# A change to a kernel

A Trainium2 kernel in Tile for eight cores. Each change is traced through the code before it is run; then its result is given, and at the end why.

## The inputs

From the reference program:

~~~python
D_MODEL = 1024
BATCH = 1
SEQ = 512
DEPTH = 2
GRID_W = 64
CTX_LEN = 256
N_HEADS = 8
QK_NOPE = 64
QK_ROPE = 32
V_DIM = 64
Q_LORA = 256
KV_LORA = 128
ROPE_BASE = 10000.0
Q_BLOCK = 128
SGU_DIM = 256
SGU_HEADS = 4
CHUNK = 128
POOL_DIM = 256
POOL_WINDOWS = (2, 4, 8, 16)
N_POOL = len(POOL_WINDOWS)
POOL_GDIM = POOL_DIM // N_POOL
FOURIER_DIM = 256
FOURIER_HEADS = 4
ATTN_DIM = N_HEADS * V_DIM
MIX_DIM = ATTN_DIM + SGU_DIM + POOL_DIM + FOURIER_DIM
OFF_Q = 0
OFF_KV = OFF_Q + Q_LORA
OFF_KR = OFF_KV + KV_LORA
OFF_SGU = OFF_KR + QK_ROPE
OFF_POOL = OFF_SGU + 2 * SGU_DIM
OFF_FOURIER = OFF_POOL + POOL_DIM
IN_DIM = OFF_FOURIER + FOURIER_DIM
D_FF = ((8 * D_MODEL + 3 * 256 - 1) // (3 * 256)) * 256
LN_EPS = 1e-6
DEEPNORM_ALPHA = (2.0 * DEPTH) ** 0.25
DEEPNORM_BETA = (8.0 * DEPTH) ** -0.25
kernel_name = 'hybrid_parallel_mixer_dit'
~~~

The reference program's inputs, by name, type and shape, before any split over the cores:

~~~text
x: bfloat16 [1, 512, 1024]
c: bfloat16 [1, 1024]
ctx: bfloat16 [1, 256, 1024]
c_ctx: bfloat16 [1024]
w_mod: bfloat16 [2, 1024, 6144]
b_mod: bfloat16 [2, 6144]
w_in: bfloat16 [2, 1024, 1440]
q_norm: bfloat16 [2, 256]
w_uq: bfloat16 [2, 256, 768]
kv_norm: bfloat16 [2, 128]
w_uk: bfloat16 [2, 128, 512]
w_uv: bfloat16 [2, 128, 512]
sgu_ln_g: bfloat16 [2, 256]
sgu_ln_b: bfloat16 [2, 256]
w_spatial: bfloat16 [2, 4, 128, 128]
b_spatial: bfloat16 [2, 4, 128]
w_pool: bfloat16 [2, 4, 64, 64]
pool_scale: bfloat16 [2, 256]
w_fourier: bfloat16 [2, 256, 256]
w_out: bfloat16 [2, 1280, 1024]
ln1_g: bfloat16 [2, 1024]
ln1_b: bfloat16 [2, 1024]
w_ffn1: bfloat16 [2, 1024, 2816]
w_ffn3: bfloat16 [2, 1024, 2816]
w_ffn2: bfloat16 [2, 2816, 1024]
ln2_g: bfloat16 [2, 1024]
ln2_b: bfloat16 [2, 1024]
~~~

## The kernel

This version passes the check below. Parts that the changes do not touch are left out, as marked.

~~~python
import contextlib
import numpy as np
import concourse.bass as bass
from concourse import mybir
BF = mybir.dt.bfloat16
F16 = mybir.dt.float16
F32 = mybir.dt.float32
F32R = mybir.dt.float32r
ALU = mybir.AluOpType
ACTF = mybir.ActivationFunctionType
AX = mybir.AxisListType.X
G8 = [list(range(8))]
ALPHA = (2.0 * 2) ** 0.25
EPS = 1e-6
SCALE = 96.0 ** -0.5
YS = 16.0
CORES = ("core_a", "core_b", "hbm")
def input_shard_spec():
    return {
        "x": (None, CORES, None),
        "ctx": (None, CORES, None),
        "w_ffn1": (None, None, CORES),
        "w_ffn3": (None, None, CORES),
        "w_ffn2": (None, CORES, None),
    }
def _rope_tables():
# ... lines 27 to 31 left out
    for a in range(2):
        for b in range(2):
            r = slice(a * 16 + b * 8, a * 16 + b * 8 + 8)
            cos[r] = np.cos(ang[a]).T
            sin[r] = np.sin(ang[a]).T * (1 if b else -1)
    tab = np.zeros((8, 32, 2, 96), np.float32)
    tab[:, :, 0, 64:] = 1.0
    for c in range(8):
        tab[c, :, 0, :64] = cos[:, c * 64:c * 64 + 64]
        tab[c, :, 1, :64] = sin[:, c * 64:c * 64 + 64]
    return tab
def _dft(n):
    k = np.outer(np.arange(n), np.arange(n)) % n
    a = 2 * np.pi * k / n
    return np.cos(a), np.sin(a)
def _fourier_tables():
    tab = np.zeros((8, 96, 8, 192), np.float32)
    cx, sx = _dft(512)
    cc, sc = _dft(256)
    cx, sx, cc, sc = cx / 512 ** 0.5, -sx / 512 ** 0.5, cc / 16.0, -sc / 16.0
    for c in range(8):
        for r in range(8):
            tab[c, :64, r, 0:64] = cx[r * 64:r * 64 + 64, c * 64:c * 64 + 64]
            tab[c, :64, r, 64:128] = sx[r * 64:r * 64 + 64, c * 64:c * 64 + 64]
            tab[c, 64:, r, 128:160] = cc[r * 32:r * 32 + 32, c * 32:c * 32 + 32]
            tab[c, 64:, r, 160:192] = sc[r * 32:r * 32 + 32, c * 32:c * 32 + 32]
    return tab.astype(np.float16)
def _channel_dft():
    c, s = _dft(64)
    tab = np.zeros((128, 2, 128), np.float32)
    for h in range(2):
        q = slice(h * 64, h * 64 + 64)
        tab[q, 0, q] = c / 8
        tab[q, 1, q] = s / 8
    return tab.astype(np.float16)
def _pool_matrix(L, w):
    m = np.zeros((L, L))
    for t in range(L):
        lo, hi = max(t - w // 2, 0), min(t + w // 2, L)
        m[t, lo:hi] = 1.0 / (hi - lo)
        m[t, t] -= 1.0
    return m
def _pool_tables():
    tab = np.zeros((8, 128, 4, 96), np.float32)
    for g, w in enumerate((2, 4, 8, 16)):
        for L, n, row0, col0 in ((512, 64, 0, 0), (256, 32, 80, 64)):
            m = _pool_matrix(L, w)
            for c in range(8):
                for i in range(n + 16):
                    src = c * n - 8 + i
                    if 0 <= src < L:
                        tab[c, row0 + i, g, col0:col0 + n] = m[c * n:c * n + n, src]
    return tab.astype(np.float16)
def _group_masks():
    tab = np.zeros((8, 2, 96), np.float32)
    for r in range(8):
        cols = slice(64, 96) if r % 2 else slice(0, 64)
        if r % 4 < 2:
            tab[r, 0, cols] = -1.0 / YS
        else:
            tab[r, 1, cols] = 1.0 / YS
    return tab
def kernel(tc, ins, outs):
    nc = tc.nc
    V, S, P, T, D = nc.vector, nc.scalar, nc.gpsimd, nc.tensor, nc.sync
    ds = bass.ds
    SYNC = mybir.DependencyInfo(mybir.DependencyClass.Sync, mybir.DependencyReason.DATA)
    c_rope = nc.inline_tensor(_rope_tables(), name="c_rope")
    c_four = nc.inline_tensor(_fourier_tables(), name="c_four")
    c_cdft = nc.inline_tensor(_channel_dft(), name="c_cdft")
    c_pool = nc.inline_tensor(_pool_tables(), name="c_pool")
    c_mask = nc.inline_tensor(_group_masks(), name="c_mask")
    c_eye32 = nc.inline_tensor(np.eye(128, dtype=np.float32), name="c_eye32")
    def behind(trigger):
        return contextlib.nullcontext() if trigger is None else tc.issue_after(trigger.ins)
    def banks(i, j):
        tc.declare_no_dep(i.ins, j.ins, reason="different PSUM banks")
    queue = []
    def load(out, in_, paced=False):
        i = D.dma_start(out=out, in_=in_)
        if paced:
            if len(queue) >= 2:
                tc.add_manual_dep(i.ins, queue[-2].ins.name, SYNC, reason="paced prefetch")
            queue.append(i)
        return i
    ENG = mybir.EngineType
    with tc.manual_schedule(engines={ENG.PE, ENG.DVE, ENG.Activation, ENG.SP}), \
            tc.sbuf_pool(name="sp", bufs=1) as sp, tc.sbuf_pool(name="wp", bufs=1) as wp, \
            tc.psum_pool(name="pb", bufs=3) as pb, tc.psum_pool(name="ps", bufs=2) as pss:
        def st(shape, dt, name, **k):
            return sp.tile(shape, dt, name=name, **k)
        def big(name):
            return pb.tile([128, 2, 512], F32, name=name, tag="big")
        def small(name, shape=None, dt=F32):
            return pss.tile(shape or [128, 512], dt, name=name, tag="small")
        pid = D.partition_id()
        p2 = D.snap(pid % 2)
        p4 = D.snap(pid % 4)
        def exchange(dst, src, pat, kind, stream=None):
            with tc.collective(replica_groups=G8, shared_outs=[dst], sems=1, stream=stream) as cc:
                (r,) = cc.sems
                inc = cc.remote_dma_broadcast_einops(dst, src, remote_sem=r, **{kind: pat})
                cc.wait_inc(r, inc, acquire=[dst])
        def allgather(dst, src, pat="R p f -> S p R f", stream=None):
            exchange(dst, src, pat, "repeat", stream)
        def alltoall(dst, src, pat="R p S f -> S p R f", stream=None):
            exchange(dst, src, pat, "rearrange", stream)
        def send(cc, sem, pairs, kind, pat):
            with tc.high_priority():
                inc = sum(cc.remote_dma_broadcast_einops(d, s, remote_sem=sem, **{kind: pat}) for d, s in pairs)
            cc.wait_inc(sem, inc, acquire=[d for d, _ in pairs])
        def warm(n):
            scratch = small("warm")
            for _ in range(n):
                T.matmul(scratch[:], lhsT=eyeb[:], rhs=eyeb[:].unsqueeze(1).to_broadcast([128, 4, 128]), start=True, stop=True)
        rowsB = st([90, 128], BF, "rowsB")
        eye32 = st([128, 128], F32, "eye32")
        load(eye32[:], c_eye32[:, :])
        load(rowsB[0:8, :], ins["c"][0].rearrange("(r p) -> r p", p=128))
        load(rowsB[8:16, :], ins["c_ctx"].rearrange("(r p) -> r p", p=128))
        wmod = {}
        def load_wmod(l, ms):
            for m in ms:
                w = wp.tile([128, 8, 128], BF, name=f"wm{l}{m}", tag=f"wm{m}")
                load(w[:], ins["w_mod"][l].rearrange("(k p) (m n) -> p m k n", p=128, n=1024)[:, m, :, ds(pid * 128, 128)], paced=True)
                wmod[l, m] = w
        load_wmod(0, (0, 1))
        xin = st([96, 1024], BF, "xin", tag="xin")
        load(xin[0:64, :], ins["x"][0])
        load(xin[64:96, :], ins["ctx"][0])
        rowsA = st([96, 128], BF, "rowsA")
        load(rowsA[:], ins["b_mod"].rearrange("l (r p) -> (l r) p", p=128))
        off = {}
        o = 16
        row_loads = []
        for n, r in (("q_norm", 2), ("kv_norm", 1), ("pool_scale", 2), ("ln1_g", 8), ("ln1_b", 8), ("ln2_g", 8), ("ln2_b", 8)):
            off[n] = (o, r)
            row_loads.append((rowsB[o:o + 2 * r, :], ins[n].rearrange("l (r p) -> (l r) p", p=128)))
            o += 2 * r
        eyeb = st([128, 128], BF, "eyeb")
# ... lines 172 to 181 left out
        for t, d in ((meanr, 1024), (kvr, 128), (qrr, 256)):
            P.tensor_scalar(out=t[:], in0=onesf[:], scalar1=1.0 / d, scalar2=0.0, op0=ALU.mult, op1=ALU.add)
        dum = st([1, 8], F32, "dum")
        S.activation(dum[0:1, 0:1], onesf[0:1, 0:1], ACTF.Silu, scale=0.0)
        vecs = st([128, 186], F32, "vecs")
        def vec(n, l):
            o, r = off[n]
            return vecs[:, 96 + o + l * r:96 + o + l * r + r]
        pt = small("pt_c", [128, 16], BF)
        T.transpose(pt[:], rowsB[0:16, :], eyeb[0:16, 0:16])
        sil = st([128, 8, 2], F32, "sil")
# ... lines 193 to 195 left out
        V.tensor_tensor(out=silh[:, :, 2:4], in0=sil[:], in1=silh[:, :, 0:2], op=ALU.subtract)
        S.activation(dum[0:1, 0:1], sil[0:1, 0, 0:1], ACTF.Sqrt, scale=0.0)
        MD = {}
        def adaln(l, m0, m1):
            n = m1 - m0
            pm = small("pm")
            for j in range(n):
                for k in range(8):
                    T.matmul(pm[:, j * 4:j * 4 + 4], lhsT=wmod[l, m0 + j][:, k, :], rhs=silh[:, k, :], start=(k == 0), stop=(k == 7))
            ms = st([128, n, 2], F32, f"ms{l}{m0}")
            V.tensor_reduce(out=ms[:], in_=pm[:, 0:4 * n].rearrange("p (j h c) -> p j c h", j=n, h=2), axis=AX, op=ALU.add)
            mg = st([128, 8, n, 2], F32, f"mg{l}{m0}")
            allgather(mg[:].rearrange("p r a b -> p r (a b)"), ms[:].rearrange("p a b -> p (a b)"), stream=f"mod{m0 > 0}")
            md = st([128, 8, n, 2], F32, f"md{l}{m0}")
            for m in range(m0, m1):
                MD[l, m] = md[:, :, m - m0, :]
            def finish(eng):
                bm = vecs[:, l * 48 + m0 * 8:l * 48 + m1 * 8].rearrange("p (m k) -> p k m", k=8)
                eng.tensor_tensor(out=md[:], in0=mg[:], in1=bm.unsqueeze(3).to_broadcast([128, 8, n, 2]), op=ALU.add)
                for m in range(m0, m1):
                    if m in (1, 4):
                        eng.tensor_scalar(out=MD[l, m], in0=MD[l, m], scalar1=1.0, scalar2=0.0, op0=ALU.add, op1=ALU.add)
            return finish
        finish0 = adaln(0, 0, 2)
        GR = [(0, 0, 64), (1, 64, 96)]
# ... lines 221 to 224 left out
        X = st([128, 8, 96], F32, "X0", tag="y")
# ... lines 226 to 229 left out
        W = {}
        def load_in(l, extra=()):
            w = W[l] = {}
            src = ins["w_in"][l].rearrange("(k p) n -> p k n", p=128)
            winA = w["winA"] = wp.tile([128, 8, 416], BF, name="winA", tag="winA")
            winB = w["winB"] = wp.tile([128, 8, 1024], BF, name="winB", tag="winB")
            wuk = w["wuk"] = wp.tile([128, 512], BF, name="wuk", tag="wuk")
            wuv = w["wuv"] = wp.tile([128, 512], BF, name="wuv", tag="wuv")
            wuq = w["wuq"] = wp.tile([128, 2, 8, 128], BF, name="wuq", tag="wuq")
            wsr = w["wsr"] = wp.tile([96, 4, 128], BF, name="wsr", tag="wsr")
            bsb = w["bsb"] = wp.tile([128, 2, 96], BF, name="bsb", tag="bsb")
            lng = w["lng"] = wp.tile([96, 2, 256], BF, name="lng", tag="lng")
            wpb = w["wpb"] = wp.tile([128, 2, 128], BF, name="wpb", tag="wpb")
            wf = w["wf"] = wp.tile([128, 2, 256], BF, name="wf", tag="wf")
# ... lines 244 to 268 left out
        def prep_qk(l):
            w = W[l]
            wkr = wp.tile([128, 8, 128], BF, name="wkr", tag="wkr")
# ... lines 272 to 283 left out
        def prep_mix(l):
            w = W[l]
            pw = small("pw", [128, 4, 96], BF)
            for g in range(4):
                T.transpose(pw[:, g, :], w["wsr"][:, g, :], eyeb[0:96, 0:96])
            wsT = wp.tile([128, 4, 96], BF, name="wsT", tag="wsT")
            V.tensor_copy(wsT[:], pw[:])
            AB = wp.tile([128, 2, 2, 256], F16, name="AB", tag="AB")
            for m in range(2):
                pab = small("pab")
                for i in range(2):
                    T.matmul(pab[:, i * 256:i * 256 + 256], lhsT=cdft[:, i, :], rhs=w["wf"][:, m, :], start=True, stop=True)
                S.copy(AB[:, m], pab[:].rearrange("p (i n) -> p i n", i=2))
            w["wsT"], w["AB"] = wsT, AB
        def load_out(l):
            wom = wp.tile([128, 6, 1024], BF, name="wom", tag="wom")
            for t in range(0, 6, 2):
                load(wom[:, t:t + 2], ins["w_out"][l, 512 + t * 128:768 + t * 128, :].rearrange("(r p) n -> p r n", p=128), True)
            woa = wp.tile([64, 8, 1024], BF, name="woa", tag="woa")
            for r in range(0, 8, 4):
                load(woa[:, r:r + 4], ins["w_out"][l, r * 64:r * 64 + 256, :].rearrange("(r p) n -> p r n", p=64), True)
            W[l].update(wom=wom, woa=woa)
        def load_ffn(l):
            w13 = wp.tile([128, 2, 8, 352], BF, name="w13", tag="w13")
            for k in range(0, 8, 4):
                for i, n in enumerate(("w_ffn1", "w_ffn3")):
                    load(w13[:, i, k:k + 4], ins[n][l].rearrange("(k p) n -> p k n", p=128)[:, k:k + 4], True)
            w2 = wp.tile([128, 3, 1024], BF, name="w2", tag="w2")
            load(w2[:, 0:2], ins["w_ffn2"][l, 0:256, :].rearrange("(t p) n -> p t n", p=128), True)
            load(w2[0:96, 2], ins["w_ffn2"][l, 256:352, :], True)
            W[l].update(w13=w13, w2=w2)
# ... lines 315 to 326 left out
        VQ = st([96, 8, 192], F16, "VQ")
        P.memset(VQ[:], 0.0)
        FS = st([96, 768], F16, "FS")
        FA = st([128, 10, 768], F16, "FA")
# ... lines 331 to 335 left out
        AO = st([64, 8, 96], F16, "AO")
        AT = st([64, 8, 96], F16, "AT")
        hf = st([128, 8, 96], F32, "hf", tag="ysq")
        hh = st([128, 8, 96], F16, "hh", tag="hh")
        hl = st([128, 8, 96], F16, "hl", tag="hl")
        finish0(V)
        for c0 in (6, 0, 2, 4):
            for k in (c0, c0 + 1):
                for g, a, b in GR:
                    sc, sh = MD[0, 1][:, k, g:g + 1], MD[0, 0][:, k, g:g + 1]
                    if c0 == 6:
                        S.activation(hf[:, k, a:b], X[:, k, a:b], ACTF.Identity, scale=sc, bias=sh)
                    else:
                        V.tensor_scalar(out=hf[:, k, a:b], in0=X[:, k, a:b], scalar1=sc, scalar2=sh, op0=ALU.mult, op1=ALU.add)
        for c0 in (0, 2, 4, 6):
            S.copy(hh[:, c0:c0 + 2, :], hf[:, c0:c0 + 2, :])
            V.tensor_tensor(out=hl[:, c0:c0 + 2, :], in0=hf[:, c0:c0 + 2, :], in1=hh[:, c0:c0 + 2, :], op=ALU.subtract)
        warm(8)
        pt = small("pt_rows", [128, 90], BF)
        T.transpose(pt[:], rowsB[:], eyeb[0:90, 0:90])
        V.tensor_copy(vecs[:, 112:186], pt[:, 16:90])
        xa = st([128, 8, 96], F32, "xa0", tag="xa")
        P.tensor_scalar(out=xa[:], in0=X[:], scalar1=ALPHA, scalar2=0.0, op0=ALU.mult, op1=ALU.add)
        def coefs(l, gname, bname, lm, msc, msh):
            gb = st([128, 8, 4], F32, f"gb{gname}{l}")
            P.tensor_tensor(out=gb[:, :, 0:2], in0=MD[lm, msc], in1=b8(vec(gname, l)), op=ALU.mult)
            P.tensor_tensor(out=gb[:, :, 2:4], in0=MD[lm, msc], in1=b8(vec(bname, l)), op=ALU.mult)
            P.tensor_tensor(out=gb[:, :, 2:4], in0=gb[:, :, 2:4], in1=MD[lm, msh], op=ALU.add)
            cols = st([128, 8, 8], F16, f"cols{gname}{l}")
            P.tensor_copy(cols[:, :, 0:4], gb[:])
            P.tensor_tensor(out=cols[:, :, 4:8], in0=gb[:], in1=cols[:, :, 0:4], op=ALU.subtract)
            return gb, cols
        def gain_tile(gb, NT, tag):
            GB = st([128, 8, 96], F32, "GB" + tag, tag="GB")
            for g, a, b in GR:
                if b <= NT:
                    P.tensor_scalar(out=GB[:, :, a:b], in0=gb[:, :, g].unsqueeze(2).to_broadcast([128, 8, b - a]), scalar1=1.0 / YS, scalar2=0.0, op0=ALU.mult, op1=ALU.add)
            return GB
        alph = st([128, 2, 2, 2, 8], F32, "alph")
        for i, n in enumerate(("ln1_g", "ln1_b", "ln2_g", "ln2_b")):
            for l in range(2):
                P.tensor_scalar(out=alph[:, i // 2, i % 2, l, :], in0=vec(n, l), scalar1=ALPHA, scalar2=0.0, op0=ALU.mult, op1=ALU.add)
        PROJ = ((256, 384, 192, "winA"), (0, 128, 288, "wkr"), (0, 128, 0, "winA"), (128, 256, 96, "winA"))
        def project(pA, w, k, hh, hl, last):
            for j, (lo, hi, o0, src) in enumerate(PROJ):
                dst = pA[:, 0, o0:o0 + 96]
                for i, hp in enumerate((hh, hl)):
                    T.matmul(dst, lhsT=w[src][:, k, lo:hi], rhs=hp[:, k, :], start=(k + i + j == 0), stop=(last and i == 1), skip_group_check=True)
        pA = big("pA")
        for k in range(8):
            project(pA, W[0], k, hh, hl, k == 7)
        for l in range(2):
            NT = 96 if l == 0 else 64
            groups = GR if l == 0 else GR[:1]
            L = str(l)
            w = W[l]
            winB = w["winB"]
            VK = st([96, 8, 256], F16, "VK" + L, tag="VK")
            sq = st([128, 3, 96], F32R, "sq" + L, tag="sq")
            pA3 = pA[:, 0, 0:288].rearrange("p (a b) -> p a b", a=3)
            S.activation(sq[:], pA3, ACTF.Square)
            ropek = rope
            if l == 1:
                ropek = st([128, 2, 96], F32, "ropek")
                V.tensor_tensor(out=ropek[64:128], in0=rope[64:128], in1=rsb[64:128].unsqueeze(1).to_broadcast([64, 2, 96]), op=ALU.mult)
            krf = st([128, 3, 96], F32, "krf" + L, tag="krf")
            V.tensor_tensor(out=krf[64:96, 0, :], in0=pA[64:96, 0, 288:384], in1=ropek[64:96, 0, :], op=ALU.mult)
            V.tensor_tensor(out=krf[64:96, 1, :], in0=pA[96:128, 0, 288:384], in1=ropek[96:128, 1, :], op=ALU.mult)
            P.tensor_tensor(out=krf[64:96, 2, :], in0=krf[64:96, 0, :], in1=krf[64:96, 1, :], op=ALU.add)
            krh = st([128, 2, 96], F16, "krh" + L, tag="krh")
            P.tensor_copy(krh[64:96, 0, :], krf[64:96, 2, :])
            P.tensor_tensor(out=krh[64:96, 1, :], in0=krf[64:96, 2, :], in1=krh[64:96, 0, :], op=ALU.subtract)
            P.tensor_copy(VK[64:96, :, 0:192], krh[64:96].rearrange("p a b -> p (a b)").unsqueeze(1).to_broadcast([32, 8, 192]))
            rs = st([128, 2, 96], F32, "rs" + L, tag="rs")
            cf = st([128, 3, 96], F32, "cf" + L, tag="cf")
            ch = st([128, 2, 3, 96], F16, "ch" + L, tag="ch")
            pst = small("pst")
            T.matmul(pst[:, 0:96], lhsT=kvr[:], rhs=sq[:, 2, :], start=True, stop=True)
            for m in range(2):
                T.matmul(pst[:, 96:192], lhsT=qrr[:], rhs=sq[:, m, :], start=(m == 0), stop=(m == 1))
            pB = big("pB")
            def rowpart(i, lo, hi):
                for k in range(8):
                    T.matmul(pB[0:NT, i, 0:hi - lo], lhsT=hh[:, k, 0:NT], rhs=winB[:, k, lo:hi], start=(k == 0), stop=(l == 0 and k == 7))
                if l == 1:
                    T.matmul(pB[0:NT, i, 0:hi - lo], lhsT=R8b[:, 0:NT], rhs=GW[:, 512 + lo:512 + hi], start=False, stop=True)
            rowpart(0, 256, 512)
            pu = small("pu")
            for m in range(2):
                for k in range(8):
                    T.matmul(pu[:, m * 96:m * 96 + NT], lhsT=winB[:, k, m * 128:m * 128 + 128], rhs=hh[:, k, 0:NT], start=(k == 0), stop=(l == 0 and k == 7))
                if l == 1:
                    T.matmul(pu[:, m * 96:m * 96 + NT], lhsT=GW[:, 512 + m * 128:640 + m * 128], rhs=R8b[:, 0:NT], start=False, stop=True)
            pst2 = pst[:, 0:192].rearrange("p (a b) -> p a b", a=2)
            if l == 0:
                V.tensor_scalar(out=rs[:], in0=pst2, scalar1=EPS, scalar2=None, op0=ALU.add)
            else:
                V.tensor_tensor(out=rs[:], in0=pst2, in1=epsv[:].unsqueeze(1).to_broadcast([128, 2, 96]), op=ALU.add)
            S.activation(rs[:], rs[:], ACTF.Sqrt)
            V.reciprocal(rs[:, 0, :], rs[:, 0, :])
            V.scalar_tensor_tensor(out=cf[:, 2, :], in0=pA3[:, 2, :], scalar=vec("kv_norm", l), in1=rs[:, 0, :], op0=ALU.mult, op1=ALU.mult)
            S.copy(ch[:, 0, 2, :], cf[:, 2, :])
            V.tensor_tensor(out=ch[:, 1, 2, :], in0=cf[:, 2, :], in1=ch[:, 0, 2, :], op=ALU.subtract)
            V.reciprocal(rs[:, 1, :], rs[:, 1, :])
            for m in range(2):
                V.scalar_tensor_tensor(out=cf[:, m, :], in0=pA3[:, m, :], scalar=vec("q_norm", l)[:, m:m + 1], in1=rs[:, 1, :], op0=ALU.mult, op1=ALU.mult)
            S.copy(ch[:, 0, 0:2, :], cf[:, 0:2, :])
            V.tensor_tensor(out=ch[:, 1, 0:2, :], in0=cf[:, 0:2, :], in1=ch[:, 0, 0:2, :], op=ALU.subtract)
            ut = st([128, 2, 96], F32, "ut" + L, tag="ut")
            puv = pu[:, 0:192].rearrange("p (a b) -> p a b", a=2)[:, :, 0:NT]
            if l == 0:
                S.copy(ut[:, :, 0:NT], puv)
            else:
                V.tensor_tensor(out=ut[:, :, 0:NT], in0=puv, in1=rsb[:, 0:NT].unsqueeze(1).to_broadcast([128, 2, NT]), op=ALU.mult)
            bst = st([96, 6], F32, "bst" + L, tag="bst")
            V.bn_stats(out=bst[0:NT], in_=pB[0:NT, 0, 0:256])
            mv = st([96, 4], F32, "mv" + L, tag="mv")
            V.bn_aggr(out=mv[0:NT, 0:2], in_=bst[0:NT])
            V.tensor_scalar(out=mv[0:NT, 2:3], in0=mv[0:NT, 1:2], scalar1=EPS if l == 0 else tokc[0:NT, 1:2], scalar2=None, op0=ALU.add)
            S.activation(mv[0:NT, 3:4], mv[0:NT, 2:3], ACTF.Sqrt)
            S.activation(dum[0:1, 1:2], mv[0:1, 3:4], ACTF.Exp, scale=0.0)
            pK = big("pK")
            for s in range(8):
                for i in range(2):
                    T.matmul(pK[0:64, s // 4, (s % 4) * 96:(s % 4) * 96 + 96], lhsT=w["wuk"][:, s * 64:s * 64 + 64], rhs=ch[:, i, 2, :], start=(i == 0), stop=(i == 1))
            pV = small("pV")
            for i in range(2):
                T.matmul(pV[0:96, :], lhsT=ch[:, i, 2, :], rhs=w["wuv"][:], start=(i == 0), stop=(i == 1))
            pQ = big("pQ")
            for s in range(8):
                for k in range(2):
                    for i in range(2):
                        T.matmul(pQ[:, s // 4, (s % 4) * 96:(s % 4) * 96 + NT], lhsT=w["wuq"][:, k, s, :], rhs=ch[:, i, k, 0:NT], start=(k + i == 0), stop=(k + i == 2))
            pK4 = pK[0:64, :, 0:384].rearrange("p a (s t) -> p a s t", s=4)
            VK4 = VK[:].rearrange("p (a s) f -> p a s f", a=2)
            VQ4 = VQ[:].rearrange("p (a s) f -> p a s f", a=2)
            AK = st([96, 8, 256], F16, "AK" + L, tag="AK")
            pQ4 = pQ[:, :, 0:384].rearrange("p a (s t) -> p a s t", s=4)
            qr = st([128, 2, 8, 96], F32, "qr" + L, tag="qr")
            qf = st([128, 8, 96], F32, "qf" + L, tag="y")
            qr4 = qr[:].rearrange("p c (a s) t -> p c a s t", a=2)
            qf4 = qf[:].rearrange("p (a s) t -> p a s t", a=2)
            bc = lambda ap: ap.unsqueeze(1).to_broadcast([32, 4, NT])
            khi = [S.copy(VK4[0:64, a, :, 0:96], pK4[:, a]) for a in range(2)]
            klo = [V.tensor_tensor(out=VK4[0:64, a, :, 96:192], in0=pK4[:, a], in1=VK4[0:64, a, :, 0:96], op=ALU.subtract) for a in range(2)]
            banks(klo[0], khi[1])
            S.copy(VK[:, :, 192:256], pV[0:96, :].rearrange("p (s d) -> p s d", s=8))
            alltoall(AK[:], VK[:], stream="kv")
            qcp = [S.copy(qf4[0:64, a, :, 0:NT], pQ4[0:64, a, :, 0:NT]) for a in range(2)]
            for a in range(2):
                for c, b in ((0, 64), (1, 96)):
                    i = V.tensor_tensor(out=qr4[64:96, c, a, :, 0:NT], in0=pQ4[b:b + 32, a, :, 0:NT], in1=bc(rope[b:b + 32, c, 0:NT]), op=ALU.mult)
                    banks(i, qcp[1 - a])
                V.tensor_tensor(out=qf4[64:96, a, :, 0:NT], in0=qr4[64:96, 0, a, :, 0:NT], in1=qr4[64:96, 1, a, :, 0:NT], op=ALU.add)
                S.copy(VQ4[0:96, a, :, 0:NT], qf4[0:96, a, :, 0:NT])
            for a in range(2):
                V.tensor_tensor(out=VQ4[0:96, a, :, 96:96 + NT], in0=qf4[0:96, a, :, 0:NT], in1=VQ4[0:96, a, :, 0:NT], op=ALU.subtract)
            LQ = st([96, 2, 768], F16, "LQ" + L, tag="ysq")
            with tc.collective(replica_groups=G8, shared_outs=[LQ[:]], sems=1, stream="q") as cc:
                pairs = []
                for i in range(2):
                    pairs.append((LQ[:, i, 0:512].rearrange("p (r t) -> p r t", t=64), VQ[:, :, i * 96:i * 96 + 64]))
                    if l == 0:
                        pairs.append((LQ[:, i, 512:768].rearrange("p (r t) -> p r t", t=32), VQ[:, :, i * 96 + 64:i * 96 + 96]))
                send(cc, cc.sems[0], pairs, "rearrange", "R p S f -> S p R f")
            rowpart(1, 512, 1024)
            vn = st([96, 256], F32, "vn" + L, tag="vn")
            V.reciprocal(mv[0:NT, 3:4], mv[0:NT, 3:4])
            V.tensor_scalar(out=vn[0:NT], in0=pB[0:NT, 0, 0:256], scalar1=mv[0:NT, 0:1], scalar2=mv[0:NT, 3:4], op0=ALU.subtract, op1=ALU.mult)
            if l == 0:
                S.copy(FS[0:NT, 256:768], pB[0:NT, 1, :])
            else:
                S.activation(FS[0:NT, 256:768], pB[0:NT, 1, :], ACTF.Copy, scale=tokc[0:NT, 0:1])
            V.tensor_tensor(out=vn[0:NT], in0=vn[0:NT], in1=w["lng"][0:NT, 0, :], op=ALU.mult)
            V.tensor_tensor(out=FS[0:NT, 0:256], in0=vn[0:NT], in1=w["lng"][0:NT, 1, :], op=ALU.add)
            allgather(FA[0:NT, 1:9, :], FS[0:NT, :], stream="fpv")
            prep_mix(l)
            if l == 0:
                adaln(0, 2, 6)(P)
            gb2, cols2 = coefs(l, "ln1_g", "ln1_b", l, 4, 3)
            GB2 = gain_tile(gb2, NT, "a" + L)
            for j in range(2):
                load(sgx[j * 64:j * 64 + 64, :], FA[0:64, ds((pid // 2) * 2 + (1 + j), 1), 0:256].rearrange("p a f -> p (a f)"))
            load(plx[0:8, :], FA[56:64, ds(pid, 1), 256:512].rearrange("p a f -> p (a f)"))
            load(plx[8:72, :], FS[0:64, 256:512])
            load(plx[72:80, :], FA[0:8, ds(pid + 2, 1), 256:512].rearrange("p a f -> p (a f)"))
            if l == 0:
                load(plx[80:88, :], FA[88:96, ds(pid, 1), 256:512].rearrange("p a f -> p (a f)"))
                load(plx[88:120, :], FS[64:96, 256:512])
                load(plx[120:128, :], FA[64:72, ds(pid + 2, 1), 256:512].rearrange("p a f -> p (a f)"))
                for j in range(4):
                    load(sgc[j * 32:j * 32 + 32, :], FA[64:96, ds((pid // 4) * 4 + (1 + j), 1), 0:256].rearrange("p a f -> p (a f)"))
                load_ffn(0)
                load_wmod(1, range(6))
                load_in(1)
            mix6 = st([128, 6, 96], F16, "mix6" + L, tag="mix6")
            pfv = lambda t: t[:, 0:192].rearrange("p (a b) -> p a b", a=2)[:, :, 0:NT]
            zf = st([128, 2, 2, 96], F16, "zf" + L, tag="zf")
            def fourier1():
                pz = small("pz")
                zw = 192 if l == 0 else 128
                for m in range(2):
                    for r in range(8):
                        T.matmul(pz[:, m * 192:m * 192 + zw], lhsT=FA[0:NT, 1 + r, 512 + m * 128:640 + m * 128], rhs=four[0:NT, r, 0:zw], start=(r == 0), stop=(r == 7))
                pzv = pz[:, 0:384].rearrange("p (m z) -> p m z", m=2)
                S.copy(zf[:, :, :, 0:64], pzv[:, :, 0:128].rearrange("p m (c t) -> p m c t", c=2))
                if l == 0:
                    V.tensor_copy(zf[:, :, :, 64:96], pzv[:, :, 128:192].rearrange("p m (c t) -> p m c t", c=2))
            def gating():
                pg = small("pg")
                for g in range(4):
                    q, o = (g % 2) * 64, (g // 2) * 96
                    T.matmul(pg[q:q + 64, o:o + 64], lhsT=sgx[:, g * 64:g * 64 + 64], rhs=w["wsT"][:, g, 0:64], start=True, stop=True)
                    if l == 0:
                        T.matmul(pg[q:q + 64, o + 64:o + 96], lhsT=sgc[:, g * 64:g * 64 + 64], rhs=w["wsT"][:, g, 64:96], start=True, stop=True)
                sg = st([128, 2, 96], F32, "sg" + L, tag="sg")
                V.tensor_tensor(out=sg[:, :, 0:NT], in0=pfv(pg), in1=w["bsb"][:, :, 0:NT], op=ALU.add)
                P.tensor_tensor(out=mix6[:, 0:2, 0:NT], in0=sg[:, :, 0:NT], in1=ut[:, :, 0:NT], op=ALU.mult)
            pmx = st([128, 2, 96], F16, "pmx" + L, tag="pmx")
            def pool1():
                pp_ = small("pp_")
                for g in range(4):
                    q = (g % 2) * 64
                    T.matmul(pp_[q:q + 64, (g // 2) * 96:(g // 2) * 96 + NT], lhsT=plx[:, g * 64:g * 64 + 64], rhs=ptab[:, g, 0:NT], start=True, stop=True)
                S.copy(pmx[:, :, 0:NT], pfv(pp_))
            def fourier2():
                pf = small("pf")
                for m2 in range(2):
                    for i, (m, c) in enumerate(((0, 0), (0, 1), (1, 0), (1, 1))):
                        T.matmul(pf[:, m2 * 96:m2 * 96 + NT], lhsT=w["AB"][:, m, c, m2 * 128:m2 * 128 + 128], rhs=zf[:, m, c, 0:NT], start=(i == 0), stop=(i == 3))
                S.copy(mix6[:, 4:6, 0:NT], pfv(pf))
            def pool2():
                pw2 = small("pw2")
                for m in range(2):
                    T.matmul(pw2[:, m * 96:m * 96 + NT], lhsT=w["wpb"][:, m, :], rhs=pmx[:, m, 0:NT], start=True, stop=True)
                for m in range(2):
                    V.tensor_scalar(out=mix6[:, 2 + m, 0:NT], in0=pw2[:, m * 96:m * 96 + NT], scalar1=vec("pool_scale", l)[:, m:m + 1], scalar2=None, op0=ALU.mult)
            tiles = [(j, False) for j in range(4)] + ([(j, True) for j in range(2)] if l == 0 else [])
            state = {}
            def scores(t):
                j, ctx = tiles[t]
                ps = big("ps_s")
                pp = ((0, 0), (0, 1), (1, 0))
                nk, wd = (1, 32) if ctx else (2, 96)
                qb = (512 if ctx else 0) + j * 128
                for b in range(nk):
                    for i, (qi, ki) in enumerate(pp):
                        lq = LQ[:, qi, qb:qb + 128]
                        if ctx:
                            T.matmul(ps[:, 0, 0:256], lhsT=lq, rhs=AK[:, :, 64 + ki * 96:96 + ki * 96], start=(i == 0), stop=(i == 2))
                        else:
                            T.matmul(ps[:, b, 0:384], lhsT=lq, rhs=AK[:, 4 * b:4 * b + 4, ki * 96:ki * 96 + 96], start=(i == 0), stop=(i == 2))
                sv = ps[:, 0:1, 0:256] if ctx else ps[:, :, 0:384]
                mx = st([128, 4], F32, "mx", tag="mx", bufs=3)
                V.tensor_reduce(out=mx[:, 0:1], in_=sv, axis=mybir.AxisListType.XY, op=ALU.max)
                V.tensor_scalar(out=mx[:, 1:2], in0=mx[:, 0:1], scalar1=-SCALE, scalar2=None, op0=ALU.mult)
                pr = st([128, 8 * 96], F16, "pr", tag="pr", bufs=3)
                n = 8 * wd
                S.activation(pr[:, 0:n].rearrange("p (a b) -> p a b", a=nk), sv, ACTF.Exp, bias=mx[:, 1:2], scale=SCALE, accum_out=mx[:, 2:3])
                state[t] = (mx, pr, wd, n)
            def normalise(t):
                mx, pr, wd, n = state[t]
                V.reciprocal(mx[:, 3:4], mx[:, 2:3])
                V.tensor_scalar(out=pr[:, 0:n], in0=pr[:, 0:n], scalar1=mx[:, 3:4], scalar2=None, op0=ALU.mult)
            def turn(t):
                mx, pr, wd, n = state[t]
                pT = small("pT", [128, 8, 128], F16)
                for r in range(8):
                    T.transpose(pT[96 - wd:96, r, :], pr[:, r * wd:r * wd + wd], eyeh[:])
                pt_ = st([96, 12, 128], F16, "pt_", tag="yp", bufs=3)
                S.copy(pt_[96 - wd:96, 4:8], pT[96 - wd:96, 4:8])
                V.tensor_copy(pt_[96 - wd:96, 0:4], pT[96 - wd:96, 0:4])
                state[t] = (pt_, wd)
            def weigh(t):
                j, ctx = tiles[t]
                pt_, wd = state[t]
                po = small("po")
                for r in range(8):
                    T.matmul(po[0:64, 0:128], lhsT=AK[96 - wd:96, r, 192:256], rhs=pt_[96 - wd:96, r, :], start=(r == 0), stop=(r == 7))
                qs, q0, q1 = (slice(4 * j, 4 * j + 4), 64, 96) if ctx else (slice(2 * j, 2 * j + 2), 0, 64)
                S.copy(AO[:, qs, q0:q1], po[0:64, 0:128].rearrange("p (a b) -> p a b", b=q1 - q0))
            n = len(tiles)
            fill = {2: (fourier1,), 3: (pool1, gating), 4: (fourier2, pool2)}
            warm(8)
            scores(0)
            scores(1)
            for t in range(n + 1):
                if t < n:
                    normalise(t)
                if t + 2 < n:
                    scores(t + 2)
                if t < n:
                    turn(t)
                if t >= 1:
                    weigh(t - 1)
                for f in fill.get(t, ()):
                    f()
            S.activation(dum[0:1, 2:3], AO[0:1, 7, 63:64], ACTF.Sqrt, scale=0.0)
            alltoall(AT[:], AO[:], stream="q")
            pO = big("pO")
            for m in range(8):
                o = pO[:, m // 4, (m % 4) * 96:(m % 4) * 96 + NT]
                for t in range(6):
                    T.matmul(o, lhsT=w["wom"][:, t, m * 128:m * 128 + 128], rhs=mix6[:, t, 0:NT], start=(t == 0 and m % 4 == 0), stop=False, skip_group_check=True)
            if l == 0:
                finish1 = adaln(1, 0, 6)
            GW13 = st([8, 2, 352], F32R, "GW13" + L, tag="GW13")
            for i in range(2):
                pg8 = small("pg8")
                for k in range(8):
                    T.matmul(pg8[0:8, 0:352], lhsT=cols2[:, k, :], rhs=w["w13"][:, i, k, :], start=(k == 0), stop=(k == 7))
                S.copy(GW13[:, i, :], pg8[0:8, 0:352])
            for m in range(8):
                o = pO[:, m // 4, (m % 4) * 96:(m % 4) * 96 + NT]
                for r in range(8):
                    T.matmul(o, lhsT=w["woa"][:, r, m * 128:m * 128 + 128], rhs=AT[:, r, 0:NT], start=False, stop=(r == 7), skip_group_check=True)
            def resid(src, base, gi, tag, GB=None, lo=None, pair_done=None, stage=None, after=None):
                y = st([128, 8, 96], F32, "y" + tag, tag="y")
                y16 = st([128, 8, 96], F16, "y16" + tag, tag="y16")
                ysq = st([128, 8, 96], F32R, "ysq" + tag, tag="ysq")
                hi = st([128, 8, NT], F16, "hi" + tag, tag="hh") if GB is not None else None
                pt = big("pt_ln")[:, 0, :]
                def stats(c):
                    for m in (2 * c, 2 * c + 1):
                        T.matmul(pt[:, 0:NT], lhsT=meanh[:], rhs=y16[:, m, 0:NT], start=(m == 0), stop=(m == 7), skip_group_check=True)
                        T.matmul(pt[:, 96:96 + NT], lhsT=meanr[:], rhs=ysq[:, m, 0:NT], start=False, stop=(m == 7), skip_group_check=True)
                    if stage is not None:
                        stage(c, hi)
                for c in range(4):
# ... lines 665 to 668 left out
                    for mm in range(2):
                        m = 2 * c + mm
                        for g, a, b in groups:
                            V.scalar_tensor_tensor(out=y[:, m, a:b], in0=pc[mm][:, a:b], scalar=MD[l, gi][:, m, g:g + 1], in1=base[:, m, a:b], op0=ALU.mult, op1=ALU.add)
                    if lo is not None:
                        yg = st([128, 2, 96], F32, "yg" + tag, tag="yg")
                        V.tensor_tensor(out=yg[:, :, 0:NT], in0=y[:, hs, 0:NT], in1=GB[:, hs, 0:NT], op=ALU.mult)
                        S.copy(hi[:, hs, :], yg[:, :, 0:NT])
                        V.tensor_tensor(out=lo[:, hs, 0:NT], in0=yg[:, :, 0:NT], in1=hi[:, hs, :], op=ALU.subtract)
                    elif GB is not None:
                        V.tensor_tensor(out=hi[:, hs, :], in0=y[:, hs, 0:NT], in1=GB[:, hs, 0:NT], op=ALU.mult)
                    if pair_done is not None:
                        pair_done(c, hi)
                    S.activation(ysq[:, hs, 0:NT], y[:, hs, 0:NT], ACTF.Square)
                    with behind(after):
                        P.tensor_copy(y16[:, hs, 0:NT], y[:, hs, 0:NT])
# ... lines 685 to 687 left out
                V.tensor_copy(mean, pt[:, 0:NT])
                S.activation(var, pt[:, 0:NT], ACTF.Square)
                V.scalar_tensor_tensor(out=var, in0=pt[:, 96:96 + NT], scalar=EPS, in1=var, op0=ALU.add, op1=ALU.subtract)
                S.activation(std, var, ACTF.Sqrt)
                return y, hi, mean, var, rstd, std
            def rank_rows(mean, std, tag):
                r8 = st([8, 3, 96], F32, "r8f" + tag, tag="r8f")
                V.tensor_tensor(out=r8[:, 0, 0:NT], in0=mean[0:8], in1=gmask[:, 0, 0:NT], op=ALU.mult)
                V.tensor_tensor(out=r8[:, 1, 0:NT], in0=std[0:8], in1=gmask[:, 1, 0:NT], op=ALU.mult)
                R8 = st([8, 96], F32R, "R8" + tag, tag="R8")
                V.tensor_tensor(out=R8[:, 0:NT], in0=r8[:, 0, 0:NT], in1=r8[:, 1, 0:NT], op=ALU.add)
                return R8
            kb = lambda v, n: v.unsqueeze(1).to_broadcast([128, n, NT])
            cb = lambda v, n: v.unsqueeze(2).to_broadcast([128, v.shape[1], n])
            HAp = [FA[:, 1 + 2 * c:3 + 2 * c, :].rearrange("p a (b f) -> p (a b) f", b=4)[:, :, 0:2 * NT] for c in range(4)]
            RSA = st([128, 8, 96], F32, "RSA" + L, tag="AK")
            R8A = st([8, 8, 96], F32R, "R8A" + L, tag="VK")
            with tc.collective(replica_groups=G8, shared_outs=[*HAp, RSA[:, :, 0:NT], R8A[:, :, 0:NT]], sems=5, stream="h") as cc:
                def push(c, hi):
                    send(cc, cc.sems[c], [(HAp[c], hi[:, 2 * c:2 * c + 2, :].rearrange("p k t -> p (k t)"))], "repeat", "R p f -> S p R f")
# ... lines 708 to 711 left out
                rs16 = st([128, 96], F32, "rs16" + L, tag="rs16")
                V.tensor_scalar(out=rs16[:, 0:NT], in0=rstd, scalar1=YS, scalar2=None, op0=ALU.mult)
                send(cc, cc.sems[4], [(R8A[:, :, 0:NT], R8a[:, 0:NT]), (RSA[:, :, 0:NT], rs16[:, 0:NT])], "repeat", "R p f -> S p R f")
            S.activation(dum[0:1, 3:4], std[0:1, 0:1], ACTF.Silu, scale=0.0)
# ... lines 716 to 732 left out
            FT = ((0, 128), (128, 256), (256, 352))
            N4 = 4 * NT
            def up(pu_, b, c, f, i):
                lo, hi = FT[f]
                for k in range(2):
                    T.matmul(pu_[f][0:hi - lo, i, 0:N4], lhsT=w13[:, i, 2 * c + k, lo:hi], rhs=hv[c][:, 4 * b:4 * b + 4, k, :], start=(c + k == 0), stop=False)
                if c == 3:
                    T.matmul(pu_[f][0:hi - lo, i, 0:N4], lhsT=GW13[:, i, lo:hi], rhs=R8A[:, 4 * b:4 * b + 4, 0:NT], start=False, stop=True)
            def gate_unit(pu_, b, f):
                n = FT[f][1] - FT[f][0]
                rsv = RSA[0:n, 4 * b:4 * b + 4, 0:NT]
                t13 = st([128, 2, 384], F32, "t13", tag="yp", bufs=3)
                tv = t13[0:n, :, 0:N4]
                for i in range(2):
                    V.tensor_tensor(out=tv[:, i].rearrange("p (r t) -> p r t", r=4), in0=pu_[f][0:n, i, 0:N4].rearrange("p (r t) -> p r t", r=4), in1=rsv, op=ALU.mult)
                    if i == 0:
                        S.activation(tv[:, 0], tv[:, 0], ACTF.Silu)
                V.tensor_tensor(out=Gt[0:n, f, b, 0:N4], in0=tv[:, 0], in1=tv[:, 1], op=ALU.mult)
# ... lines 751 to 764 left out
            if l == 0:
                load_ffn(1)
                GW = st([8, 1536], F32R, "GW")
# ... lines 768 to 772 left out
            AY = [FA[:, 1 + 2 * c:3 + 2 * c, :].rearrange("p a (b f) -> p (a b) f", b=4)[:, :, 0:2 * NT] for c in range(4)]
# ... lines 774 to 792 left out
            def down_sum(c):
                pS = small("pS")
                for r in range(8):
                    T.matmul(pS[:, 0:2 * NT], lhsT=eyeh[:], rhs=AY[c][:, r, :], start=(r == 0), stop=(r == 7))
                return [pS[:, 0:NT], pS[:, NT:2 * NT]]
# ... lines 798 to 800 left out
                def stage(c, hi):
                    for k in (2 * c, 2 * c + 1):
                        project(pA, W[1], k, hi, lo16, False)
# ... lines 804 to 827 left out
        po = pb.tile([64, 1024], BF, name="po_out", tag="big")
# ... lines 829 to 836 left out
        xg = wp.tile([64, 8, 1024], BF, name="xg", tag="woa")
# ... lines 838 to 842 left out
~~~

## The check

Each version is built for the chip and then run in the instruction-level simulator with its race detector on. The run must end, and the outputs must be finite and agree with the reference within bounds. A version can fail by a data race, a semaphore race, a deadlock, NaN or inf, wrong values, a read of memory that it has not written, or a refusal by the build. The simulator fills memory that was never written with NaN and refuses most reads of bytes that still belong to an earlier tile. Tile gives a tile its slot at its first write; tiles of one tag take their slots in the order in which the code first writes them, while other ready work may be reordered; a deadlock over slots is found when the kernel is built.

## Change 1, to the kernel above

~~~diff
--- before.py
+++ after.py
@@ -105,7 +105,7 @@
     def behind(trigger):
         return contextlib.nullcontext() if trigger is None else tc.issue_after(trigger.ins)
     def banks(i, j):
-        tc.declare_no_dep(i.ins, j.ins, reason="different PSUM banks")
+        tc.declare_no_dep(i.ins, j.ins, reason="disjoint PSUM reads")
     queue = []
     def load(out, in_, paced=False):
         i = D.dma_start(out=out, in_=in_)
@@ -419,13 +419,17 @@
                     T.matmul(pB[0:NT, i, 0:hi - lo], lhsT=hh[:, k, 0:NT], rhs=winB[:, k, lo:hi], start=(k == 0), stop=(l == 0 and k == 7))
                 if l == 1:
                     T.matmul(pB[0:NT, i, 0:hi - lo], lhsT=R8b[:, 0:NT], rhs=GW[:, 512 + lo:512 + hi], start=False, stop=True)
-            rowpart(0, 256, 512)
-            pu = small("pu")
-            for m in range(2):
-                for k in range(8):
-                    T.matmul(pu[:, m * 96:m * 96 + NT], lhsT=winB[:, k, m * 128:m * 128 + 128], rhs=hh[:, k, 0:NT], start=(k == 0), stop=(l == 0 and k == 7))
-                if l == 1:
-                    T.matmul(pu[:, m * 96:m * 96 + NT], lhsT=GW[:, 512 + m * 128:640 + m * 128], rhs=R8b[:, 0:NT], start=False, stop=True)
+            def upart():
+                pu = small("pu")
+                for m in range(2):
+                    for k in range(8):
+                        T.matmul(pu[:, m * 96:m * 96 + NT], lhsT=winB[:, k, m * 128:m * 128 + 128], rhs=hh[:, k, 0:NT], start=(k == 0), stop=(l == 0 and k == 7))
+                    if l == 1:
+                        T.matmul(pu[:, m * 96:m * 96 + NT], lhsT=GW[:, 512 + m * 128:640 + m * 128], rhs=R8b[:, 0:NT], start=False, stop=True)
+                return pu
+            if l == 1:
+                rowpart(0, 256, 512)
+                pu = upart()
             pst2 = pst[:, 0:192].rearrange("p (a b) -> p a b", a=2)
             if l == 0:
                 V.tensor_scalar(out=rs[:], in0=pst2, scalar1=EPS, scalar2=None, op0=ALU.add)
@@ -442,18 +446,21 @@
             S.copy(ch[:, 0, 0:2, :], cf[:, 0:2, :])
             V.tensor_tensor(out=ch[:, 1, 0:2, :], in0=cf[:, 0:2, :], in1=ch[:, 0, 0:2, :], op=ALU.subtract)
             ut = st([128, 2, 96], F32, "ut" + L, tag="ut")
-            puv = pu[:, 0:192].rearrange("p (a b) -> p a b", a=2)[:, :, 0:NT]
-            if l == 0:
-                S.copy(ut[:, :, 0:NT], puv)
-            else:
-                V.tensor_tensor(out=ut[:, :, 0:NT], in0=puv, in1=rsb[:, 0:NT].unsqueeze(1).to_broadcast([128, 2, NT]), op=ALU.mult)
             bst = st([96, 6], F32, "bst" + L, tag="bst")
-            V.bn_stats(out=bst[0:NT], in_=pB[0:NT, 0, 0:256])
             mv = st([96, 4], F32, "mv" + L, tag="mv")
-            V.bn_aggr(out=mv[0:NT, 0:2], in_=bst[0:NT])
-            V.tensor_scalar(out=mv[0:NT, 2:3], in0=mv[0:NT, 1:2], scalar1=EPS if l == 0 else tokc[0:NT, 1:2], scalar2=None, op0=ALU.add)
-            S.activation(mv[0:NT, 3:4], mv[0:NT, 2:3], ACTF.Sqrt)
-            S.activation(dum[0:1, 1:2], mv[0:1, 3:4], ACTF.Exp, scale=0.0)
+            def gate_rows():
+                puv = pu[:, 0:192].rearrange("p (a b) -> p a b", a=2)[:, :, 0:NT]
+                if l == 0:
+                    S.copy(ut[:, :, 0:NT], puv)
+                else:
+                    V.tensor_tensor(out=ut[:, :, 0:NT], in0=puv, in1=rsb[:, 0:NT].unsqueeze(1).to_broadcast([128, 2, NT]), op=ALU.mult)
+                V.bn_stats(out=bst[0:NT], in_=pB[0:NT, 0, 0:256])
+                V.bn_aggr(out=mv[0:NT, 0:2], in_=bst[0:NT])
+                V.tensor_scalar(out=mv[0:NT, 2:3], in0=mv[0:NT, 1:2], scalar1=EPS if l == 0 else tokc[0:NT, 1:2], scalar2=None, op0=ALU.add)
+                S.activation(mv[0:NT, 3:4], mv[0:NT, 2:3], ACTF.Sqrt)
+                S.activation(dum[0:1, 1:2], mv[0:1, 3:4], ACTF.Exp, scale=0.0)
+            if l == 1:
+                gate_rows()
             pK = big("pK")
             for s in range(8):
                 for i in range(2):
@@ -498,7 +505,15 @@
                     if l == 0:
                         pairs.append((LQ[:, i, 512:768].rearrange("p (r t) -> p r t", t=32), VQ[:, :, i * 96 + 64:i * 96 + 96]))
                 send(cc, cc.sems[0], pairs, "rearrange", "R p S f -> S p R f")
+            if l == 0:
+                rowpart(0, 256, 512)
+                pu = upart()
             rowpart(1, 512, 1024)
+            if l == 0:
+                gate_rows()
+            warm(12)
+            if l == 0:
+                finishm = adaln(0, 2, 6)
             vn = st([96, 256], F32, "vn" + L, tag="vn")
             V.reciprocal(mv[0:NT, 3:4], mv[0:NT, 3:4])
             V.tensor_scalar(out=vn[0:NT], in0=pB[0:NT, 0, 0:256], scalar1=mv[0:NT, 0:1], scalar2=mv[0:NT, 3:4], op0=ALU.subtract, op1=ALU.mult)
@@ -511,7 +526,7 @@
             allgather(FA[0:NT, 1:9, :], FS[0:NT, :], stream="fpv")
             prep_mix(l)
             if l == 0:
-                adaln(0, 2, 6)(P)
+                finishm(P)
             gb2, cols2 = coefs(l, "ln1_g", "ln1_b", l, 4, 3)
             GB2 = gain_tile(gb2, NT, "a" + L)
             for j in range(2):
@@ -591,20 +606,22 @@
                 V.tensor_scalar(out=mx[:, 1:2], in0=mx[:, 0:1], scalar1=-SCALE, scalar2=None, op0=ALU.mult)
                 pr = st([128, 8 * 96], F16, "pr", tag="pr", bufs=3)
                 n = 8 * wd
+                state[t] = (mx, pr, wd, n, sv, nk)
+            def expo(t):
+                mx, pr, wd, n, sv, nk = state[t]
                 S.activation(pr[:, 0:n].rearrange("p (a b) -> p a b", a=nk), sv, ACTF.Exp, bias=mx[:, 1:2], scale=SCALE, accum_out=mx[:, 2:3])
-                state[t] = (mx, pr, wd, n)
             def normalise(t):
-                mx, pr, wd, n = state[t]
+                mx, pr, wd, n, _, _ = state[t]
                 V.reciprocal(mx[:, 3:4], mx[:, 2:3])
                 V.tensor_scalar(out=pr[:, 0:n], in0=pr[:, 0:n], scalar1=mx[:, 3:4], scalar2=None, op0=ALU.mult)
             def turn(t):
-                mx, pr, wd, n = state[t]
+                mx, pr, wd, n, _, _ = state[t]
                 pT = small("pT", [128, 8, 128], F16)
                 for r in range(8):
                     T.transpose(pT[96 - wd:96, r, :], pr[:, r * wd:r * wd + wd], eyeh[:])
                 pt_ = st([96, 12, 128], F16, "pt_", tag="yp", bufs=3)
-                S.copy(pt_[96 - wd:96, 4:8], pT[96 - wd:96, 4:8])
-                V.tensor_copy(pt_[96 - wd:96, 0:4], pT[96 - wd:96, 0:4])
+                i = S.copy(pt_[96 - wd:96, 5:8], pT[96 - wd:96, 5:8])
+                banks(V.tensor_copy(pt_[96 - wd:96, 0:5], pT[96 - wd:96, 0:5]), i)
                 state[t] = (pt_, wd)
             def weigh(t):
                 j, ctx = tiles[t]
@@ -616,9 +633,10 @@
                 S.copy(AO[:, qs, q0:q1], po[0:64, 0:128].rearrange("p (a b) -> p a b", b=q1 - q0))
             n = len(tiles)
             fill = {2: (fourier1,), 3: (pool1, gating), 4: (fourier2, pool2)}
-            warm(8)
             scores(0)
+            expo(0)
             scores(1)
+            expo(1)
             for t in range(n + 1):
                 if t < n:
                     normalise(t)
@@ -626,6 +644,8 @@
                     scores(t + 2)
                 if t < n:
                     turn(t)
+                if t + 2 < n:
+                    expo(t + 2)
                 if t >= 1:
                     weigh(t - 1)
                 for f in fill.get(t, ()):
~~~

### Trace

**Step 1, the diff in order.**
- `banks` keeps its call, `tc.declare_no_dep(i.ins, j.ins, ...)`. Only the reason text changes, from "different PSUM banks" to "disjoint PSUM reads".
- `rowpart(0, 256, 512)` and the `pu` matmuls stay in place for l = 1, with `pu` built by `upart()`. For l = 0 they move behind the LQ collective. Tags: `big` (pB, 3 slots) and `small` (pu, 2 slots).
- The `ut`, `bn_stats`, `mv`, Sqrt and Exp lines become `gate_rows()`, in place at l = 1 and after `rowpart(1, ...)` at l = 0.
- `warm(12)` is new in both layers. `adaln(0, 2, 6)` moves ahead of `vn` and its finish is called at the old place.
- The Exp leaves `scores` and becomes `expo`. The state tuple grows to six entries.
- `turn` splits `pT` 5/3 instead of 4/4, and passes the two copies to `banks`.
- `warm(8)` before `scores(0)` goes. `expo` calls are added at 0, 1 and t + 2.

**Step 2, names.** Does `gate_rows` find `pu` and `pB`? It closes over the kernel's variables. At l = 0, `pu = upart()` runs before `gate_rows()`; at l = 1, `pu = upart()` also precedes it. `ut`, `bst` and `mv` are made before the `def`. `finishm` is set and used only under `l == 0`. All names are bound.

**Step 3, the `big` slots at l = 0.** A slot is given at first write, so the order is now pA, pK, pQ, pB, where it was pA, pB, pK, pQ. pB is the fourth and needs pA's slot. pA's last readers are the `cf` lines through `pA3` and the `krf` products, all earlier on DVE and not dependent on pB. They complete, so pB gets its slot. Then ps0 takes pK's slot (readers `khi`, `klo`), ps1 takes pQ's (readers `qcp` and the `qr4` products), and ps2 takes pB's (readers `bn_stats`, `vn` and the FS copy). Each reader is issued earlier and waits on nothing later. At l = 1 the old order holds. No cycle.

**Step 4, the `small` slots at l = 0.** The order is pst, pV, pu, warm, pm, pw, pab, pab. pu takes pst's slot after the `rs` add. warm takes pV's after the `S.copy(VK[:, :, 192:256], ...)` and `wuv` matmuls. pm takes pu's after `S.copy(ut...)` in `gate_rows`, which precedes it in code and waits only for `upart`. pw takes warm's, which no engine reads. pab follows pm after the `V.tensor_reduce` of `adaln`. On PE, `warm` stands behind `rowpart(1)` and needs only the old pV reader. At l = 1 the order is pst, pu, pV, warm, and warm takes pu's slot after the `ut` product. This closes.

**Step 5, data of the moved work.** Is `hh` still intact at the later `rowpart(0)`? The next tile of tag `hh` is `hi` in `resid`, far behind, and its first write waits for hh's release. `winB` of layer 0 is replaced only by `load_in(1)`, issued later. `mv[:, 3:4]` gets its Sqrt in `gate_rows` before `V.reciprocal(mv...)`. `FS[:, 256:768]` still reads pB bank 1 after `rowpart(1)`. Every byte is written before its read.

**Step 6, `adaln` moved up.** Its matmuls read `wmod[0, 2..5]` and `silh`. The load of those four is in omitted lines. The old call already came before `load_wmod(1, ...)`, so the names must be issued before the loop's old position; whether they are before the new one by a few lines cannot hinge on anything printed between the two, since no load stands there. The exchange on stream `mod1` is now before `fpv`. `finishm(P)` remains after `prep_mix`, before `coefs(..., 4, 3)` reads MD. Nothing waits in a ring.

**Step 7, the split of scores and Exp.** Prologue: scores(0), expo(0), scores(1), expo(1). Trip t = 0: normalise(0) reads `mx[:, 2:3]` that expo(0) wrote; scores(2) fills ps2 and mx2; turn(0); expo(2). Trip 1: normalise(1), scores(3) takes the `big` slot of ps0 (reader expo(0)) and mx slot of mx0 (readers done in normalise(0)); turn(1); expo(3) takes the `pr` slot of pr0, last read by turn(0)'s transposes. Middle trip 3 with n = 6: scores(5) takes ps2's slot, whose last reader expo(2) ran on trip 0. Last trip t = 6: only weigh(5). At t = 4 and 5 no scores or expo is issued. `expo` reads a six-entry state before `turn` puts in the two-entry one, which only `weigh` unpacks. ACT meets the copy of turn(t) before expo(t + 2); the copy waits for transposes of pr(t), normalised from expo(t), two trips back. No cycle.

**Step 8, `turn`.** The lines are:
`i = S.copy(pt_[96 - wd:96, 5:8], pT[96 - wd:96, 5:8])` and `banks(V.tensor_copy(pt_[96 - wd:96, 0:5], pT[96 - wd:96, 0:5]), i)`.
The writes are disjoint: index 0 to 4 and 5 to 7 of `pt_`, in SBUF. Are the reads in different banks? `pT = small("pT", [128, 8, 128], F16)` is 8 · 128 · 2 = 2048 bytes per partition, exactly one 2 KiB bank. ScalarE reads bytes 1280 to 2047 and VectorE bytes 0 to 1279 of that bank. With wd = 96 both cover partitions 0 to 95, so quadrants 0, 1 and 2; with wd = 32 both cover partitions 64 to 95, quadrant 2.

**Step 9, does anything order them?** Both depend on the eight transposes into `pT`. Tile would have serialised the same-bank pair, but `declare_no_dep` takes that edge away. The engines differ and have their own streams. On trip 0 VectorE's items ahead of the copy are normalise(0) and scores(2)'s reduction and scale, none of which waits for this ScalarE copy. ScalarE's next item is expo(2), not a signal to VectorE's copy. So once the last transpose lands, both may start together, and each lasts a few hundred elements per lane. The older calls differ: `banks(klo[0], khi[1])` pairs halves a = 0 and a = 1 of pK, whose `[128, 2, 512]` F32 shape puts each half in its own bank, and the `qcp[1 - a]` pairs do likewise.

The PSUM page of the Trainium skill states that ScalarE reading with VectorE reading on one bank and quadrant raises the collision, disjoint columns included, and that the readers mostly get wrong data. "Disjoint PSUM reads" is therefore no safety.

**Step 10, remaining.** Removing `warm(8)` takes no ordered read away: its scratch had no reader. The new operands are legal: F16 PSUM reads at offset 1280 bytes are aligned.

**Step 11, weighing.** The only fault found is the same-bank ScalarE and VectorE read in `turn`, unordered on every trip of both layers and near certain to overlap. Slots, names and the expo split close. The forecast is a PSUM bank conflict at the first `turn(0)`; the remaining doubt is whether the detector counts read against read.

Verdict before the run: it fails with a data race (chance of passing: 24 in 100).

### Result

The version failed with a data race.

~~~text
concourse.bass_interp.WorkerRaceCondition: Worker process crashed during simulation: 1 (exit code 1), 2 (exit code 1), 3 (exit code 1), 4 (exit code 1), 5 (exit code 1), 6 (exit code 1), 7 (exit code 1), 8 (exit code 1)
Worker 1 raised bass_rust.PsumBankConflict: PSUM bank conflict (core 0): DVE READ(pT_750) and the earlier Activation READ(pT_750) both use PSUM bank 7, partitions 0-31, and nothing orders them: the earlier instruction is Activation instruction #31 and engine DVE is only synchronized with Activation instructions through #29. Two engines may not access one 2048-byte PSUM bank within the same 32-partition quadrant at the same time, reads included and whether or not their bytes overlap (here partitions 0-95 on Activation and 0-95 on DVE): the bank is one single-ported RAM per partition and the har [cut]
Prior Instruction I-760 : ACT TensorCopy wait:S[PE_88]>=262 out=[dt.float16@pt__759_set+640:[[1536, 96], [1, 384]]] in=[dt.float16@pT_750_set+640:[[1024, 96], [1, 384]]]  update:S[Activation_88]++1 layer=timed_kernel
Current Instruction I-761 : DVE TensorCopy wait:S[PE_88]>=262 out=[dt.float16@pt__759_set:[[1536, 96], [1, 640]]] in=[dt.float16@pT_750_set:[[1024, 96], [1, 640]]]  update:S[DVE_88]++1 layer=timed_kernel
Prior Instruction Traceback:
File "kernel.py", line 646, in kernel
turn(t)
File "kernel.py", line 623, in turn
i = S.copy(pt_[96 - wd:96, 5:8], pT[96 - wd:96, 5:8])
~~~

## Trying a fix

Steps 8 and 9 found this fault: I-760 (`5:8`, Activation instruction #31) and I-761 (`0:5`) read `pT_750`, bank 7, and DVE is synchronized only through #29. The `banks` call in `turn` drops the edge; that edge must return. The message is cut after "the har".

~~~diff
--- before.py
+++ after.py
@@ -621,6 +621,6 @@
                     T.transpose(pT[96 - wd:96, r, :], pr[:, r * wd:r * wd + wd], eyeh[:])
                 pt_ = st([96, 12, 128], F16, "pt_", tag="yp", bufs=3)
-                i = S.copy(pt_[96 - wd:96, 5:8], pT[96 - wd:96, 5:8])
-                banks(V.tensor_copy(pt_[96 - wd:96, 0:5], pT[96 - wd:96, 0:5]), i)
+                S.copy(pt_[96 - wd:96, 5:8], pT[96 - wd:96, 5:8])
+                V.tensor_copy(pt_[96 - wd:96, 0:5], pT[96 - wd:96, 0:5])
                 state[t] = (pt_, wd)
             def weigh(t):
~~~

Tile again makes the VectorE copy wait for the ScalarE copy of the same bank. ScalarE's copy waits for the transposes, and nothing ahead of it needs the VectorE copy of the same trip, so no cycle arises. The remaining `banks` calls pair separate banks of `pK` and `pQ`. The doubt left is a fault after the first `turn(0)`, in the split Exp or in layer 1, that the stopped run hid; it weighs little. Chance of passing: 89 in 100.

The patched version passed the check.

The run confirms that restoring the edge between the two copies cures the fault and hides no second one; the patched version was not run on a chip. The patch keeps the 5/3 split and the split Exp, and gives up only the overlap of the two copies, which shared a bank. One place remains to mend: the reason in `banks` still reads "disjoint PSUM reads", though disjoint bytes within one bank and quadrant license nothing; the remaining calls rest on different banks.

## Why change 1 failed

Two engines may not access one PSUM bank in the same 32-partition quadrant at once, reads and disjoint bytes included; the Trainium skill's PSUM page states it. Before the change the 4/4 copies shared the bank too, but without a `banks` call Tile's own same-bank ordering stood. By that page a chip would raise the collision where the two reads overlap in time, and the readers would mostly get wrong data.

The trace in hindsight. Steps 8 and 9 decided it. The message settles the closing doubt in step 11: the detector does count read against read.

Two slips. Step 6 says "stream `mod1`"; `f"mod{m0 > 0}"` gives `modTrue`. Step 11 says "unordered on every trip of both layers"; `turn` stands under `if t < n`, so it runs on 6 of 7 trips at l = 0 and 4 of 5 at l = 1.

Step 6 partly rested on left-out loads of `wmod[0, 2..5]`. The patched version keeps the other moves and passed, so the closures of steps 2 to 7 agree with that run.

To carry over. When a change declares two accesses by different engines independent, compute each operand's PSUM bank and 32-partition quadrant: where both share a bank and a quadrant and nothing else orders them, disjoint bytes, and even two reads, do not make them safe.
